# Prefetch of the later modulation weights by one step, a later modulation-row set-up, and an early reload of the first three heads' mLSTM output into freed K/uh/ul slots

A Trainium2 kernel in Tile, reviewed for correctness before it was run.

## The reference

~~~python
import math, functools
import jax, jax.numpy as jnp
from jax import lax
import numpy as np
D_MODEL = 1024
BATCH = 1
SEQ = 512
DEPTH = 1
CTX_LEN = 256
GRID_W = 64
M_HEADS = 4
M_WIDTH = D_MODEL
M_HEAD_DIM = M_WIDTH // M_HEADS
CHUNK = 64
H_WIDTH = D_MODEL
HY_ORDER = 2
HY_EMB = 33
HY_BANDS = (HY_EMB - 1) // 2
HY_FILTER_WIDTH = 64
DECAY_TARGET = 1e-2
FAST_DECAY_PCT = 0.3
SLOW_DECAY_PCT = 1.5
SHORT_CONV = 3
D_FF = ((8 * D_MODEL + 3 * 256 - 1) // (3 * 256)) * 256
EPS = 1e-6
NEG = -1e30
K_OFF = 0
V_OFF = M_WIDTH
G_OFF = 2 * M_WIDTH
Q_OFF = G_OFF + 4 * M_HEADS
O_OFF = Q_OFF + M_WIDTH
HY_OFF = O_OFF + M_WIDTH
MG_OFF = HY_OFF + 3 * H_WIDTH
N_IN = MG_OFF + 2 * D_MODEL
R_O = O_OFF - Q_OFF
R_HY = HY_OFF - Q_OFF
R_GM = MG_OFF - Q_OFF
R_GH = R_GM + D_MODEL
kernel_name = "hybrid_mlstm_hyena_diffusion_block"
def rmsnorm(x, g):
    xf = x.astype(jnp.float32)
    y = xf * lax.rsqrt(jnp.mean(xf * xf, axis=-1, keepdims=True) + EPS)
    return (y * g.astype(jnp.float32)).astype(x.dtype)
def seq_conv(u, w, b):
    ch = u.shape[-1]
    y = lax.conv_general_dilated(
        u, w.astype(u.dtype)[:, None, :], window_strides=(1,),
        padding=((SHORT_CONV // 2, SHORT_CONV // 2),),
        dimension_numbers=("NWC", "WIO", "NWC"), feature_group_count=ch)
    return y + b.astype(u.dtype)
def grid_conv(u, w, b, rows):
    bsz, n, ch = u.shape
    return seq_conv(u.reshape(bsz * rows, GRID_W, ch), w, b).reshape(bsz, n, ch)
def to_heads(u):
    bsz, n, _ = u.shape
    return u.reshape(bsz, n, M_HEADS, M_HEAD_DIM).transpose(0, 2, 1, 3)
def flip(u):
    return jnp.flip(u, axis=2)
def project_kvg(h, lp, conv_fn):
    f32 = jnp.float32
    p = h @ lp["w_in"][:, :Q_OFF] + lp["b_in"][:Q_OFF]
    k = jax.nn.silu(conv_fn(p[..., K_OFF:V_OFF], lp["kq_conv_w"][:, :M_WIDTH], lp["kq_conv_b"][:M_WIDTH]))
    kh = to_heads(k.astype(f32)) * (M_HEAD_DIM ** -0.5)
    vh = to_heads(p[..., V_OFF:G_OFF].astype(f32))
    bsz, n, _ = h.shape
    g = p[..., G_OFF:Q_OFF].astype(f32).reshape(bsz, n, 4, M_HEADS).transpose(2, 0, 3, 1)
    lg = (g[0], jax.nn.log_sigmoid(g[1]), g[2], jax.nn.log_sigmoid(g[3]))
    return kh, vh, lg
def mlstm_final_state(k, v, log_i, log_f):
    b = jnp.cumsum(log_f, axis=-1)
    b_end = b[..., -1]
    logw = b_end[..., None] - b + log_i
    m = jnp.maximum(b_end, jnp.max(logw, axis=-1))
    w = jnp.exp(logw - m[..., None])
    C = jnp.einsum("bhsv,bhsk->bhvk", w[..., None] * v, k)
    n = jnp.einsum("bhs,bhsk->bhk", w, k)
    return C, n, m
def mlstm_chunkwise(q, k, v, log_i, log_f, C0, n0, m0):
    bsz, nh, n, dh = q.shape
    nc = n // CHUNK
    def split(u):
        return jnp.moveaxis(u.reshape(u.shape[:2] + (nc, CHUNK) + u.shape[3:]), 2, 0)
    tril = jnp.tril(jnp.ones((CHUNK, CHUNK), dtype=bool))
    def step(carry, blk):
        C, nv, m = carry
        qb, kb, vb, ib, fb = blk
        b = jnp.cumsum(fb, axis=-1)
        logD = jnp.where(tril, b[..., :, None] - b[..., None, :] + ib[..., None, :], NEG)
        inter = b + m[..., None]
        m_t = jnp.maximum(inter, jnp.max(logD, axis=-1))
        s = jnp.einsum("bhtd,bhsd->bhts", qb, kb) * jnp.exp(logD - m_t[..., None])
        a = jnp.exp(inter - m_t)
        num = jnp.einsum("bhts,bhsd->bhtd", s, vb) + a[..., None] * jnp.einsum("bhvk,bhtk->bhtv", C, qb)
        den = jnp.sum(s, axis=-1) + a * jnp.einsum("bhk,bhtk->bht", nv, qb)
        hb = num / jnp.maximum(jnp.abs(den), jnp.exp(-m_t))[..., None]
        m_new = m_t[..., -1]
        w = jnp.exp(b[..., -1:] - b + ib - m_new[..., None])
        decay = jnp.exp(b[..., -1] + m - m_new)
        C = decay[..., None, None] * C + jnp.einsum("bhsv,bhsk->bhvk", w[..., None] * vb, kb)
        nv = decay[..., None] * nv + jnp.einsum("bhs,bhsk->bhk", w, kb)
        return (C, nv, m_new), hb
    _, hs = lax.scan(step, (C0, n0, m0), (split(q), split(k), split(v), split(log_i), split(log_f)))
    return jnp.moveaxis(hs, 0, 2).reshape(bsz, nh, n, dh)
def zero_state(bsz):
    f32 = jnp.float32
    return (jnp.zeros((bsz, M_HEADS, M_HEAD_DIM, M_HEAD_DIM), f32),
            jnp.zeros((bsz, M_HEADS, M_HEAD_DIM), f32),
            jnp.zeros((bsz, M_HEADS), f32))
def context_states(kh, vh, lg):
    li_f, lf_f, li_b, lf_b = lg
    st_f = mlstm_final_state(kh, vh, li_f, lf_f)
    st_b = mlstm_final_state(flip(kh), flip(vh), flip(li_b), flip(lf_b))
    return st_f, st_b
def head_norm(hh, g):
    mu = jnp.mean(hh, axis=-1, keepdims=True)
    var = jnp.mean(jnp.square(hh - mu), axis=-1, keepdims=True)
    y = (hh - mu) * lax.rsqrt(var + EPS)
    bsz, _, n, _ = hh.shape
    return y.transpose(0, 2, 1, 3).reshape(bsz, n, M_WIDTH) * g.astype(jnp.float32)
def hyena_spectra(n, lp):
    f32 = jnp.float32
    t = jnp.linspace(0.0, 1.0, n, dtype=f32)[:, None]
    bands = jnp.linspace(1e-4, HY_BANDS - 1, HY_BANDS, dtype=f32)
    ang = (2.0 * math.pi / n) * jnp.arange(n, dtype=f32)[:, None] * bands[None, :]
    z = jnp.concatenate([t, jnp.cos(ang), -jnp.sin(ang)], axis=-1)
    fr = lp["hy_freq"].astype(f32)
    a = jnp.sin(fr * (z @ lp["hy_w1"].astype(f32) + lp["hy_b1"].astype(f32)))
    a = jnp.sin(fr * (a @ lp["hy_w2"].astype(f32) + lp["hy_b2"].astype(f32)))
    a = jnp.sin(fr * (a @ lp["hy_w3"].astype(f32) + lp["hy_b3"].astype(f32)))
    window = jnp.exp(-t[:, :, None, None] * jnp.abs(lp["hy_decay"].astype(f32)))
    k = (a @ lp["hy_w4"].astype(f32)).reshape(n, HY_ORDER, 2, H_WIDTH) * window
    kf, kb = k[:, :, 0], k[:, :, 1]
    circ = jnp.concatenate([kf[:1] + kb[:1], kf[1:], jnp.zeros_like(kf[:1]), kb[:0:-1]], axis=0)
    return jnp.fft.rfft(jnp.moveaxis(circ, 1, 0), axis=1)
def fftconv(u, k_spec):
    n = u.shape[1]
    U = jnp.fft.rfft(u, n=2 * n, axis=1)
    return jnp.fft.irfft(U * k_spec, n=2 * n, axis=1)[:, :n]
def hyena(v, gates, spec, skip):
    z = v
    for o in range(HY_ORDER):
        z = gates[o] * (fftconv(z, spec[o]) + skip[o].astype(jnp.float32) * z)
    return z
def mixer(h, kh, vh, lg, st_f, st_b, lp, conv_fn, spec):
    f32 = jnp.float32
    p = h @ lp["w_in"][:, Q_OFF:] + lp["b_in"][Q_OFF:]
    q = jax.nn.silu(conv_fn(p[..., :R_O], lp["kq_conv_w"][:, M_WIDTH:], lp["kq_conv_b"][M_WIDTH:]))
    o = jax.nn.sigmoid(p[..., R_O:R_HY]).astype(f32)
    hy = conv_fn(p[..., R_HY:R_GM], lp["hy_conv_w"], lp["hy_conv_b"]).astype(f32)
    gm = jax.nn.sigmoid(p[..., R_GM:R_GH])
    gh = jax.nn.sigmoid(p[..., R_GH:])
    qh = to_heads(q.astype(f32))
    li_f, lf_f, li_b, lf_b = lg
    h_f = mlstm_chunkwise(qh, kh, vh, li_f, lf_f, *st_f)
    h_b = flip(mlstm_chunkwise(flip(qh), flip(kh), flip(vh), flip(li_b), flip(lf_b), *st_b))
    hm = head_norm(h_f + h_b, lp["m_norm_g"]) * o
    hv, hx1, hx2 = jnp.split(hy, 3, axis=-1)
    hh = hyena(hv, (hx1, hx2), spec, lp["hy_skip"])
    y = gm * (hm.astype(h.dtype) @ lp["w_pm"]) + gh * (hh.astype(h.dtype) @ lp["w_ph"])
    return y @ lp["w_out"]
def swiglu(h, w1, w3, w2):
    return (jax.nn.silu(h @ w1) * (h @ w3)) @ w2
def setup_inputs(seed: int = 0) -> dict:
    key = jax.random.key(seed)
    ks = iter(jax.random.split(key, 48))
    f32 = jnp.float32
    def nrm(shape, scale):
        return jax.random.normal(next(ks), shape, f32) * scale
    def uni(shape, lo, hi):
        return jax.random.uniform(next(ks), shape, f32, lo, hi)
    def gain(shape):
        return 1.0 + nrm(shape, 0.02)
    L = DEPTH
    D = D_MODEL
    b_in = jnp.concatenate([
        nrm((L, G_OFF), 0.02),
        nrm((L, M_HEADS), 0.1), uni((L, M_HEADS), 3.0, 6.0),
        nrm((L, M_HEADS), 0.1), uni((L, M_HEADS), 3.0, 6.0),
        nrm((L, N_IN - Q_OFF), 0.02)], axis=-1)
    decay_lo = -math.log(DECAY_TARGET) / SLOW_DECAY_PCT
    decay_hi = -math.log(DECAY_TARGET) / FAST_DECAY_PCT
    return {
        "x": nrm((BATCH, SEQ, D), 1.0),
        "c": nrm((BATCH, D), 1.0),
        "ctx": nrm((BATCH, CTX_LEN, D), 1.0),
        "c_ctx": nrm((D,), 1.0),
        "w_ada": nrm((L, D, 6 * D), 0.5 * D ** -0.5),
        "b_ada": nrm((L, 6 * D), 0.02),
        "norm1_g": gain((L, D)),
        "w_in": nrm((L, D, N_IN), D ** -0.5),
        "b_in": b_in,
        "kq_conv_w": nrm((L, SHORT_CONV, 2 * M_WIDTH), SHORT_CONV ** -0.5),
        "kq_conv_b": nrm((L, 2 * M_WIDTH), 0.02),
        "m_norm_g": gain((L, M_WIDTH)),
        "hy_conv_w": nrm((L, SHORT_CONV, 3 * H_WIDTH), SHORT_CONV ** -0.5),
        "hy_conv_b": nrm((L, 3 * H_WIDTH), 0.02),
        "hy_w1": nrm((L, HY_EMB, HY_FILTER_WIDTH), HY_EMB ** -0.5),
        "hy_b1": nrm((L, HY_FILTER_WIDTH), 0.02),
        "hy_w2": nrm((L, HY_FILTER_WIDTH, HY_FILTER_WIDTH), HY_FILTER_WIDTH ** -0.5),
        "hy_b2": nrm((L, HY_FILTER_WIDTH), 0.02),
        "hy_w3": nrm((L, HY_FILTER_WIDTH, HY_FILTER_WIDTH), HY_FILTER_WIDTH ** -0.5),
        "hy_b3": nrm((L, HY_FILTER_WIDTH), 0.02),
        "hy_w4": nrm((L, HY_FILTER_WIDTH, HY_ORDER * 2 * H_WIDTH), 0.05 * HY_FILTER_WIDTH ** -0.5),
        "hy_freq": 1.0 + nrm((L, HY_FILTER_WIDTH), 0.1),
        "hy_decay": uni((L, HY_ORDER, 2, H_WIDTH), decay_lo, decay_hi),
        "hy_skip": nrm((L, HY_ORDER, H_WIDTH), 0.5),
        "w_pm": nrm((L, M_WIDTH, D), M_WIDTH ** -0.5),
        "w_ph": nrm((L, H_WIDTH, D), H_WIDTH ** -0.5),
        "w_out": nrm((L, D, D), D ** -0.5),
        "norm2_g": gain((L, D)),
        "ffn_w1": nrm((L, D, D_FF), D ** -0.5),
        "ffn_w3": nrm((L, D, D_FF), D ** -0.5),
        "ffn_w2": nrm((L, D_FF, D), D_FF ** -0.5),
        "final_g": gain((D,)),
    }
def reference(x, c, ctx, c_ctx, w_ada, b_ada, norm1_g, w_in, b_in, kq_conv_w, kq_conv_b,
              m_norm_g, hy_conv_w, hy_conv_b, hy_w1, hy_b1, hy_w2, hy_b2, hy_w3, hy_b3,
              hy_w4, hy_freq, hy_decay, hy_skip, w_pm, w_ph, w_out, norm2_g,
              ffn_w1, ffn_w3, ffn_w2, final_g):
    rows = x.shape[1] // GRID_W
    lat_conv = functools.partial(grid_conv, rows=rows)
    seq_len = x.shape[1]
    ctx_len = ctx.shape[1]
    silu_c = jax.nn.silu(c)
    silu_cc = jax.nn.silu(c_ctx)
    ctx_s = ctx
    for l in range(DEPTH):
        last = l == DEPTH - 1
        lp = {
            "w_in": w_in[l], "b_in": b_in[l], "kq_conv_w": kq_conv_w[l], "kq_conv_b": kq_conv_b[l],
            "m_norm_g": m_norm_g[l], "hy_conv_w": hy_conv_w[l], "hy_conv_b": hy_conv_b[l],
            "hy_w1": hy_w1[l], "hy_b1": hy_b1[l], "hy_w2": hy_w2[l], "hy_b2": hy_b2[l],
            "hy_w3": hy_w3[l], "hy_b3": hy_b3[l], "hy_w4": hy_w4[l], "hy_freq": hy_freq[l],
            "hy_decay": hy_decay[l], "hy_skip": hy_skip[l],
            "w_pm": w_pm[l], "w_ph": w_ph[l], "w_out": w_out[l],
        }
        mod = (silu_c @ w_ada[l] + b_ada[l])[:, None, :]
        sh1, sc1, g1, sh2, sc2, g2 = jnp.split(mod, 6, axis=-1)
        modc = silu_cc @ w_ada[l] + b_ada[l]
        csh1, csc1, cg1, csh2, csc2, cg2 = jnp.split(modc, 6, axis=-1)
        hc = rmsnorm(ctx_s, norm1_g[l]) * (1.0 + csc1) + csh1
        khc, vhc, lgc = project_kvg(hc, lp, seq_conv)
        st_f, st_b = context_states(khc, vhc, lgc)
        h = rmsnorm(x, norm1_g[l]) * (1.0 + sc1) + sh1
        kh, vh, lg = project_kvg(h, lp, lat_conv)
        y = mixer(h, kh, vh, lg, st_f, st_b, lp, lat_conv, hyena_spectra(seq_len, lp))
        if not last:
            zero = zero_state(ctx_s.shape[0])
            yc = mixer(hc, khc, vhc, lgc, zero, zero, lp, seq_conv, hyena_spectra(ctx_len, lp))
            ctx_s = ctx_s + cg1 * yc
            hc2 = rmsnorm(ctx_s, norm2_g[l]) * (1.0 + csc2) + csh2
            ctx_s = ctx_s + cg2 * swiglu(hc2, ffn_w1[l], ffn_w3[l], ffn_w2[l])
        x = x + g1 * y
        h2 = rmsnorm(x, norm2_g[l]) * (1.0 + sc2) + sh2
        x = x + g2 * swiglu(h2, ffn_w1[l], ffn_w3[l], ffn_w2[l])
    return rmsnorm(x, final_g)
_drawn_inputs = setup_inputs
def setup_inputs(seed=0):
    import zlib
    import numpy as np
    out = dict(_drawn_inputs(seed))
    spreads = {}
    factors = {'ctx': 46.024,
     'c_ctx': 24.088,
     'b_ada': 2.894,
     'norm1_g': 8.0,
     'kq_conv_w': 69.869,
     'kq_conv_b': 200.0,
     'm_norm_g': 200.0,
     'hy_conv_b': 8.0,
     'hy_b1': 8.0,
     'hy_b2': 8.0,
     'hy_b3': 8.0,
     'hy_freq': 8.0,
     'hy_decay': 4.983,
     'norm2_g': 31.965,
     'final_g': 19.23}
    for name, (base, spread) in spreads.items():
        noise = np.random.default_rng([zlib.crc32(name.encode()), seed]).standard_normal(out[name].shape)
        drawn = base * np.exp(spread * noise) if base else spread * noise
        out[name] = __import__('jax').numpy.asarray(drawn.astype(out[name].dtype))
    for name, factor in factors.items():
        out[name] = (out[name] * factor).astype(out[name].dtype)
    return out
~~~

## The kernel before

This version passed the check below.

Parts that the change does not touch are left out, as marked.

~~~python
import math
import numpy as np
import concourse.bass as bass
import concourse.tile as tile
from concourse import mybir
F32 = mybir.dt.float32
F32R = mybir.dt.float32r
AF = mybir.ActivationFunctionType
ALU = mybir.AluOpType
PSUM = bass.MemoryType.PSUM
DRAM = bass.MemoryType.DRAM
D = 1024
SEQ = 512
CTX = 256
ROW = 64
NH = 4
DH = 256
DFF = 2816
KT = D // 128
FT = DFF // 128
EPS = 1e-6
NEG = -1e30
EMB = 33
SCRATCH = 8192
FW = 64
OFF_K, OFF_V, OFF_G, OFF_Q = 0, 1024, 2048, 2064
OFF_O = OFF_Q + D
OFF_H = OFF_O + D
OFF_GM = OFF_H + 3 * D
OFF_GH = OFF_GM + D
TWO_PI_HI = 6.28125
TWO_PI_LO = 2.0 * math.pi - 6.28125
MAGIC = 12582912.0
PI_IN = 3.1415925
VECS = [("cc", (KT, 2)), ("negt", (4,)), ("bin", (64,)), ("convw", (40, 3)), ("convb", (40,)), ("bada", (48, 2)),
        ("n1g", (KT, 2)), ("n2g", (KT,)), ("fing", (KT,)), ("mng", (KT,))]
def shape_constants():
# ... lines 38 to 65 left out
    c["sel"] = np.tile(np.concatenate([np.eye(8, dtype=f)] * 2, 0), (8, 1))
    c["mask"] = np.stack([np.where(s > tt, f(NEG), f(0)), np.where(s < tt, f(NEG), f(0))], 1)
    return c
def lay_out(inp):
# ... lines 70 to 81 left out
    c["cc"] = np.stack([a["c"][0], a["c_ctx"]], 1).reshape(KT, 128, 2).transpose(1, 0, 2)
    c["wada"] = a["w_ada"][0][:, 2048:].reshape(D, 32, 128).transpose(1, 2, 0)
    c["crow"] = a["c"]
    w = a["w_ada"][0][:, :2048].reshape(4, 2, 128, 2, 2, 2, 256)
# ... lines 86 to 94 left out
    c["bin"] = cols(b_in[idx])
    wv = w_in[:, OFF_V:OFF_G].reshape(2, 4, 128, NH, 256)
    c["wv"] = wv.transpose(3, 0, 2, 1, 4)
    c["wg"] = w_in[:, OFF_G:OFF_Q].reshape(2, 4, 128, 16).transpose(0, 2, 1, 3)
# ... lines 99 to 136 left out
def build(nc, tc, I, out, dbg=None):
    from contextlib import ExitStack
    st = ExitStack()
    def pool(name, bufs=1, space=None, **kw):
        if space is not None:
            kw["space"] = space
        return tc.tile_pool(name=name, bufs=bufs, **kw)
    P0 = st.enter_context(pool("p0"))
    PW = st.enter_context(pool("pw"))
    psG = st.enter_context(pool("psg", 4, PSUM))
    psH = st.enter_context(pool("psh", 4, PSUM))
    PD = st.enter_context(pool("pd", 1, DRAM))
# ... lines 149 to 152 left out
    PR = [0]
    BUFS = {"hb": 6, "K": 2, "cx2": 2, "wr": 4, "dx": 6, "dy": 6, "st": 3, "s2": 6, "big": 16, "uh": 2, "ul": 2, "hTh": 8, "hTl": 8, "wa": 4}
    HOME = {}
    def T(p, shape, dt=F32, tag=None, bufs=None):
# ... lines 157 to 161 left out
        return p.tile(list(shape), dt, tag=tag or nm, name=nm, **kw)
# ... lines 163 to 169 left out
    def dump(name, ap):
        if dbg is not None and name in dbg:
            dma(dbg[name], ap)
    def load(p, key, shape, tag=None, src=None):
        t = T(p, shape, F32, tag or key)
        dma(t[:], I[key] if src is None else src)
        return t
    def split(hi, lo, x):
        act.activation(hi, x, AF.Copy)
        dve.tensor_sub(lo, x, hi.bitcast(F32))
    def mm3(o, wh, wl, xh, xl, first, last):
        pe.matmul(o, wh, xh, start=first, stop=False)
        pe.matmul(o, wh, xl, start=False, stop=False)
        return pe.matmul(o, wl, xh, start=False, stop=last)
    WMAX = 1088
    def wsplit(src, shape):
        n = int(np.prod(shape[1:]))
        raw = T(PW, [128, WMAX], F32, "wr")
        hi = T(PW, [128, WMAX], F32R, "wh", 4)
        lo = T(PW, [128, WMAX], F32R, "wl", 4)
        def view(t):
            v = t[:, :n]
            return v if len(shape) == 2 else v.rearrange("p (a b) -> p a b", a=shape[1])
        with tc.high_priority(PR[0]):
            if isinstance(src, list):
                for s, sl in src:
                    dma(view(raw)[:, :, sl], s)
            else:
                dma(view(raw), src)
            split(hi[:, :n], lo[:, :n], raw[:, :n])
        return view(hi), view(lo)
    nvec = sum(int(np.prod(v)) for _, v in VECS)
    vecs = T(P0, [128, nvec], F32, "vecs")
# ... lines 203 to 210 left out
    n1g, n2g, fing, mng = (vec[k] for k in ("n1g", "n2g", "fing", "mng"))
    mats = T(P0, [128, 5, 128], F32, "mats")
    ident, flip, upto, since, ones = (mats[:, i] for i in range(5))
    negh = T(P0, [128, 8], F32, "negh")
    gp.memset(negh[:], -0.5)
    mngh = T(P0, [128, KT], F32, "mngh")
    dve.tensor_scalar_mul(mngh[:], mng, 0.5)
    bhalf = T(P0, [128, 64], F32, "bhalf")
    dve.tensor_scalar_mul(bhalf[:], bin_, 0.5)
    modT = T(P0, [128, 6, KT, 2], F32, "modT")
    silc = None
    FT_K, FT_Q, FT_O, FT_H, FT_GM, FT_GH = 0, 8, 16, 24, 48, 56
    CV_K, CV_Q, CV_H = 0, 8, 16
    convm = {}
    def ada_prepare(p):
        nonlocal silc
        silc = T(p, [128, KT, 32], F32, "silc")
        cc = vec["cc"]
        th = T(p, [128, KT, 2], F32, "cth")
        act.activation(th[:], cc, AF.Tanh, scale=0.5)
        cch = T(p, [128, KT, 2], F32, "cch")
        dve.tensor_scalar_mul(cch[:], cc, 0.5)
        dve.memset(silc[:], 0.0)
        dve.scalar_tensor_tensor(silc[:, :, 0:2], th[:], 1.0, cch[:], op0=ALU.add, op1=ALU.mult)
        cb2 = T(p, [128, 40], F32, "cb2")
        dve.tensor_tensor(cb2[:, 0:16], convw[:, 0:16, 1], bin_[:, 0:16], op=ALU.mult)
        dve.tensor_tensor(cb2[:, 16:40], convw[:, 16:40, 1], bin_[:, 24:48], op=ALU.mult)
        dve.tensor_add(cb2[:], cb2[:], convb)
        convm["b"] = cb2
    raws = []
    def ada_slots(p, half):
        def rows(tag, n=2):
            return [T(p, [128, 512], F32, tag)[:] for _ in range(n)]
        slots = [rows("hTh"), rows("hTh"), rows("hTl"), rows("hTl")]
        if half == 0:
            for _ in range(2):
                k = T(p, [128, 4, 512], F32, "K")
                slots += [[k[:, 0], k[:, 1]], [k[:, 2], k[:, 3]]]
        else:
            for t in ("dih", "dil", "gx1"):
                k = T(p, [128, 2, 512], F32, t, 1)
                slots.append([k[:, 0], k[:, 1]])
            slots.append(rows("cx2"))
        return slots
    def ada_load(p, half, slots):
        units = {}
        for kp in range(KT // 2):
            for a in range(2):
                if half == 0 and (kp, a) == W0:
                    dma(raws[0][:, :1024].rearrange("p (a b) -> p a b", a=KT), I["win"][FT_Q])
                u = slots.pop(0)
                for b in range(2):
                    dma(u[b], I["wada1"][half, kp, a, :, 2 * b : 2 * b + 2].rearrange("p a b -> p (a b)"))
                    for kk in range(2):
                        units[2 * kp + kk, 2 * a + b] = u[b][:, 256 * kk : 256 * kk + 256]
        return units
    def ada_first(p, half, units, tag):
        ps = bank()
        for k in range(KT):
            for g in range(4):
                m = pe.matmul(
                    ps[32 * g : 32 * g + 32, :256], silc[:, k, :], units[k, g], start=bool(k == 0), stop=bool(k == KT - 1)
                )
            if k < KT - 1:
                yield m.ins
        rows = T(p, [128, 512], F32, tag)
        copy = act.activation(rows[:, :256], ps[:, :256], AF.Copy)
        pt = bank()
        for j in range(2):
            mark = pe.transpose(pt[:, 128 * j : 128 * j + 128], rows[:, 128 * j : 128 * j + 128], ident)
        fs = slice(4 * half, 4 * half + 4)
        o = modT[:, 0:2, fs].rearrange("p a (b j) r -> p a b j r", b=2)
        i = pt[:, :256].rearrange("p (j a b r) -> p a b j r", j=2, a=2, b=2)[:, :, :, :, 0:2]
        b = bada[:, 0:16].rearrange("p (a k) r -> p a k r", a=2)[:, :, fs].rearrange("p a (b j) r -> p a b j r", b=2)
        for x in range(2):
            for y in range(2):
                dve.tensor_tensor(o[:, x, y], i[:, x, y], b[:, x, y], op=ALU.add)
        m = dve.scalar_tensor_tensor(amod[:, fs], modT[:, 1, fs], 1.0, n1g[:, fs], op0=ALU.add, op1=ALU.mult)
        yield mark.ins, m.ins, copy.ins
    def ada_later(first, last):
        for j in range(first, last):
            w = T(PW, [128, WMAX], F32, "wr")[:, :D]
            dma(w, I["wada"][j])
            s = modT[:, 2 + j // KT, j % KT, 0:1]
            dve.scalar_tensor_tensor(w, w, 1.0, crow[:], op0=ALU.mult, op1=ALU.mult, accum_out=s)
            if j % KT == KT - 1:
                m = modT[:, 2 + j // KT, :, 0]
                dve.tensor_tensor(m, m, bada[:, 16 + j - KT + 1 : 16 + j + 1, 0], op=ALU.add)
            yield
    def ada_row():
        th = T(PW, [128, WMAX], F32, "wr")[:, :D]
        dma(crow[:], I["crow"].broadcast_to([128, D]))
        act.activation(th, crow[:], AF.Tanh, scale=0.5)
        dve.tensor_scalar_mul(crow[:], crow[:], 0.5)
        dve.scalar_tensor_tensor(crow[:], th, 1.0, crow[:], op0=ALU.add, op1=ALU.mult)
    def rms_bcast(sums, nblk, pbank, p, tag):
        v = T(PW, [128, 8], F32, "rv", 2)
        for i, c in enumerate(sums if isinstance(sums, list) else [sums]):
            dve.tensor_scalar(v[:, i : i + c.shape[-1]], c, 1.0 / D, EPS, op0=ALU.mult, op1=ALU.add)
        r = T(PW, [128, 8], F32, "rr", 2)
        gp.tensor_tensor(r[:, :nblk], v[:, :nblk], negh[:, :nblk], op=ALU.pow)
        for b in range(nblk):
            pe.matmul(pbank[:, 128 * b : 128 * b + 128], r[:, b : b + 1].broadcast_to([128, 128]), ident, start=True, stop=True)
    def sq_sums(acc, x, k, nblk, p, tag, ps=None):
        n = 128 * nblk
        if k == 0:
            act.activation(acc[:, :n], x, AF.Square)
        else:
            sq = T(p, [128, 512], F32, tag)
            act.activation(sq[:, :n], x, AF.Square)
            dve.tensor_add(acc[:, :n], acc[:, :n], sq[:, :n])
        if k == KT - 1:
            for b in range(nblk):
                pe.matmul(ps[:, b : b + 1], acc[:, 128 * b : 128 * b + 128], ones[:, 0:1], start=True, stop=True)
    def filter_network(p, net):
        zT, w1, w2 = net[: 2 * EMB, :256], net[: 2 * EMB, 256:384], net[:, 384:512]
        w3, vec = net[:, 512:768].rearrange("p (a b) -> p a b", a=2), net[:, 768:772]
        F = T(p, [128, 4, SEQ], F32, "hb")
        x = zT
        for i in range(3):
            ps = bank()
            n = SEQ // 2
            if i < 2:
                pe.matmul(ps[:, :n], (w1, w2)[i], x, start=True, stop=True)
            else:
                for j in range(2):
                    pe.matmul(ps[:, n * j : n * j + n], w3[:, j], x, start=True, stop=True)
                n = SEQ
            u, k, y = F[:, 0, :n], F[:, 1, :n], F[:, 2 + i % 2, :n]
            dve.tensor_scalar(u, ps[:, :n], vec[:, i : i + 1], vec[:, 3:4], op0=ALU.add, op1=ALU.mult)
            dve.tensor_scalar(k, u, 1.0 / (2.0 * math.pi), MAGIC, op0=ALU.mult, op1=ALU.add)
            dve.tensor_scalar_sub(k, k, MAGIC)
            dve.scalar_tensor_tensor(u, k, -TWO_PI_HI, u, op0=ALU.mult, op1=ALU.add)
            dve.scalar_tensor_tensor(u, k, -TWO_PI_LO, u, op0=ALU.mult, op1=ALU.add)
            dve.tensor_scalar(u, u, PI_IN, -PI_IN, op0=ALU.min, op1=ALU.max)
            yield
            act.activation(y, u, AF.Sin)
            x = y
        stack = T(p, [128, SEQ], F32R, "astack", 1)
        tmp = T(p, [128, SEQ], F32R, "s2")
        act.activation(stack[:FW], x[:FW], AF.Copy)
        act.activation(tmp[FW:], x[FW:], AF.Copy)
        dve.tensor_sub(stack[FW:], x[FW:], tmp[FW:].bitcast(F32))
        yield stack
    def spectrum_load(p, o, c):
        dec, skip = spectrum_vectors(p, o, c)
        act.activation(dec[:], dec[:], AF.Abs)
        return dec, skip, wsplit(I["hw4"][o, c].rearrange("p f n -> p (f n)"), [128, 512])
    def spectrum_vectors(p, o, c):
        dec = T(p, [128, 512], F32, "fd", 1)
        dma(dec[:], I["hdec"][o, c].rearrange("a f n -> a (f n)").broadcast_to([128, 512]))
        skip = T(p, [1, 256], F32, "fs", 1)
        dma(skip[:], I["hskip"][o, c])
        return dec, skip
    def filter_spectrum(p, pk, stack, negt, tabs, o, c, loaded):
        th, tl = tabs
        dec, skip, (w4h, w4l) = loaded
        kk = T(p, [128, 4, 2, 256], F32, "hb")
        for r in range(4):
            win = kk[:, r].rearrange("p f n -> p (f n)")
            act.activation(win, dec[:], AF.Exp, scale=negt[:, r : r + 1])
            ps = bank()
            lhs = stack[:, 128 * r : 128 * r + 128]
            pe.matmul(ps[:], lhs, w4h, start=True, stop=False)
# ... lines 375 to 379 left out
        dve.tensor_add(sd[0:1, 0, 0], sd[0:1, 0, 0], skip[:])
        yield
        sh = T(p, [128, 2, 4, 256], F32R, "hb")
        sl = T(p, [128, 2, 4, 256], F32R, "hb")
        for i in range(2):
            split(sh[:, i], sl[:, i], sd[:, i])
        yield
        def acc(o_, terms):
            for i, (t, s, r) in enumerate(terms):
                mm3(o_, th[:, t], tl[:, t], sh[:, s, r], sl[:, s, r], i == 0, i == len(terms) - 1)
        def cosr(r):
# ... lines 391 to 410 left out
        K = T(pk, [128, 2, 4, 256], F32, "K")
# ... lines 412 to 415 left out
    def long_conv(p, uh, ul, K, tabs, inv, mid, lag):
        th, tl = tabs
        ih, il = inv
        F = [None] * 4
        ee = T(p, [128, 4, 2, 256], F32, "hb")
        flat = ee[:].rearrange("p e r n -> p e (r n)")
        for a, b in ((0, 2), (1, 3)):
            F = []
            for r in (b, a):
                f = bank()
                for i in range(2):
                    mm3(f[:, 256 * i : 256 * i + 256], th[:, 2 * r + i], tl[:, 2 * r + i], uh[:, r], ul[:, r], True, True)
                F.append(f)
            fs = flat[:, 2 * a + 1]
# ... lines 430 to 432 left out
        X = T(p, [128, 2, 4, 256], F32, "hb")
# ... lines 434 to 445 left out
        Y = T(p, [128, 2, 4, 256], F32, "hb")
        dve.tensor_sub(Y[:, 0], t1[:, 0], t1[:, 1])
        dve.tensor_add(Y[:, 1], t2[:, 0], t2[:, 1])
        PM = T(p, [128, 2, 2, 2, 256], F32, "hb")
        dve.tensor_add(PM[:, 0], Y[:, :, 0:2], Y[:, :, 2:4])
        dve.tensor_sub(PM[:, 1], Y[:, :, 0:2], Y[:, :, 2:4])
        G = T(p, [128, 4, 2, 256], F32, "hb")
        P_, R_ = PM[:, 0, :, 0], PM[:, 0, :, 1]
        M_, S_ = PM[:, 1, :, 0], PM[:, 1, :, 1]
# ... lines 455 to 474 left out
        return ys
    def gemm(ps, wh, wl, xh, xl, n, ks=range(KT)):
        for k in ks:
            m = mm3(ps[:, :n], wh[:, k], wl[:, k], xh[k][:, :n], xl[k][:, :n], k == 0, k == KT - 1)
        tails.append(m.ins)
# ... lines 480 to 517 left out
    od = T(PD, [128, KT, SEQ], F32, "od")
    vd = T(PD, [128, NH, 6, 256], F32, "vd")
    hmd = T(PD, [128, KT, SEQ], F32, "hmd")
    y2d = T(PD, [128, KT, SEQ], F32, "y2d")
    gates = T(P0, [128, 6, 16], F32, "gates")
    bgb = T(P0, [128, 16], F32, "bgb")
    dma(bgb[:], I["bg"].broadcast_to([128, 16]))
    NV = 258
    def v_weights(h):
        w = 272 if h == 0 else 256
        parts = []
        for kh in range(2):
            src = [(I["wv"][h, kh], slice(0, 256))]
            if h == 0:
                src.append((I["wg"][kh], slice(256, 272)))
            parts.append(wsplit(src, [128, 4, w]))
        return parts
    def v_head(p, h, parts):
# ... lines 536 to 539 left out
        for b0 in range(0, 6, per):
            ps = bank(psG)
            for j in range(per):
                b = b0 + j
                src, tb = (hT, b) if b < 4 else (hcT, b - 4)
                tk = slice(128 * tb, 128 * tb + 128)
                o = ps[:, 256 * j : 256 * j + w]
                for k in range(KT):
                    wh, wl = (z[:, k % 4] for z in parts[k // 4])
                    xh, xl = src[0][k][:, tk], src[1][k][:, tk]
                    pe.matmul(o, xh, wh, start=bool(k == 0), stop=False)
                    pe.matmul(o, xh, wl, start=False, stop=False)
# ... lines 552 to 594 left out
    G = {}
    def gate_math(p):
# ... lines 597 to 630 left out
        L = ps[:, 0:48].rearrange("p (b d h) -> p b d h", b=6, d=2)
# ... lines 632 to 638 left out
        LF, B = lb[:, 0], lb[:, 1]
# ... lines 640 to 685 left out
        R = S([14, 2, 4], "rt")
# ... lines 687 to 719 left out
    def target_rows():
        rr = T(PM_, [128, 512], F32R, "rrow")
        for q, (g0, n) in enumerate(((0, 4), (4, 4), (8, 3), (11, 3))):
            pr = bank()
            for j in range(n):
# ... lines 725 to 727 left out
    PIECE = (
# ... lines 729 to 763 left out
    def load_head(h):
        kh, kl = (T(PT, [128, 2048], F32R, "K")[:, :1536].rearrange("p (a b) -> p a b", a=2) for _ in range(2))
        qh, ql = T(PT, [128, 2, SEQ], F32R, "uh"), T(PT, [128, 2, SEQ], F32R, "ul")
        def staged(src, n, hi, lo, a=None):
            t = T(PW, [128, WMAX], F32, "wr")[:, :n]
            if a:
                t = t.rearrange("p (a b) -> p a b", a=a)
            dma(t, src)
            split(hi, lo, t)
        staged(qd[:, 2 * h : 2 * h + 2], 2 * SEQ, qh[:], ql[:], 2)
        if h == 0:
            fill(next(cf))
        for i in range(2):
            staged(kd[:, 2 * h + i], SEQ + CTX, kh[:, i], kl[:, i])
        if h == 0:
            fill(next(cf))
        Vh, Vl = T(PM_, [128, 6, NV], F32R, "vh"), T(PM_, [128, 6, NV], F32R, "vl")
        gp.memset(Vh[:, :, 256:257].bitcast(F32), 1.0)
# ... lines 782 to 803 left out
    def values(h, d, W, V, den, hs):
        (wh, wl), (Vh, Vl) = W, V
        for t in range(4):
            ps = bank(psG)
            src = [4, 5] + [s for s in range(4) if (s <= t if d == 0 else s >= t)]
            for j, s in enumerate(src):
                b = t - PIECE[d][s][0]
                m = mm3(ps[:, :NV], piece(wh, d, s)[:, b], piece(wl, d, s)[:, b], Vh[:, s], Vl[:, s], j == 0, j == len(src) - 1)
            tails.append(m.ins)
            dn = den[:, d, t : t + 1]
# ... lines 814 to 830 left out
    def head_out(h, hs):
# ... lines 832 to 835 left out
        for i in range(2):
# ... lines 837 to 840 left out
            dve.scalar_tensor_tensor(hg[:], o[:], 1.0, hg[:], op0=ALU.add, op1=ALU.mult)
            store(hmd[:, 2 * h + i], hg[:])
    P1 = ExitStack()
    PT = st.enter_context(pool("pt"))
    HOME.update({t: PT for t in ("hTh", "hTl", "K", "uh", "ul", "s2")})
    amod = T(P0, [128, KT, 2], F32, "amod")
    PH = P1.enter_context(pool("ph"))
# ... lines 848 to 853 left out
    fl = T(PH, [128, 10, 128], F32R, "dfl", 1)
    def tables(key, hi, lo, n):
        for j in range(0, n, 8):
            m = min(8, n - j)
            raw = T(PW, [128, WMAX], F32, "wr")
            v = raw[:, : 128 * m].rearrange("p (a b) -> p a b", a=m)
            dma(v, I[key][:, j : j + m])
            split(hi[:, j : j + m], lo[:, j : j + m], v)
    def spectrum(o, c, loaded=None):
        return filter_spectrum(PH, PH, stack, negt, (fh, fl), o, c, loaded or spectrum_load(PH, o, c))
    xt, cxt = [], []
    network = filter_network(PH, net)
    next(network)
    xt, cxt = [], []
    sums = bank()
    ax_, ac_ = T(PH, [128, 512], F32, "s2"), T(PH, [128, 512], F32, "s2")
    for q in range(4):
        t = T(PH, [128, 2, SEQ], F32, ("uh", "ul")[q % 2])
        dma(t[:], I["xT"][:, 2 * q : 2 * q + 2])
        for j in range(2):
# ... lines 874 to 882 left out
    def ahead(n):
        for _ in range(n):
            m = next(ada)
        return m
    for k in range(KT):
        sq_sums(ax_, xt[k], k, 4, PH, "s2", sums)
    next(network)
    ahead(AH[0])
    xb = bank()
    rms_bcast(sums[:, :4], 4, xb, PH, "s2")
    next(network)
    ahead(AH[1])
    for k in range(4):
        dve.tensor_tensor(xt[k], xt[k], xb[:], op=ALU.mult)
    early = []
    def early_split(i):
        raw, *hl = [
            v[:, :1024].rearrange("p (a b) -> p a b", a=KT) for v in (raws[i], T(PW, [128, WMAX], F32R, "wh", 4), T(PW, [128, WMAX], F32R, "wl", 4))
        ]
        first = act.activation(hl[0], raw, AF.Copy).ins
        early.append(hl)
        yield first
        dve.tensor_sub(hl[1], raw, hl[0].bitcast(F32))
    e0 = early_split(0)
    with tc.issue_after(next(e0)):
        tr, am, copy = ahead(8 - AH[0] - AH[1])
    with tc.issue_after(am):
# ... lines 910 to 920 left out
    hT = ([], [])
    def modulate(x, hi, lo, k, i, on_act):
        a_, b_ = amod[:, k, i : i + 1], modT[:, 0, k, i : i + 1]
        high = act.activation(hi, x, AF.Identity, bias=b_, scale=a_).ins
        t = x if on_act else T(PH, [128, 512], F32, "s2")[:, : x.shape[-1]]
        if on_act:
            act.activation(t, x, AF.Identity, bias=b_, scale=a_)
        else:
            dve.tensor_scalar(t, x, a_, b_, op0=ALU.mult, op1=ALU.add)
        return high, dve.tensor_sub(lo, t, hi.bitcast(F32)).ins
    def modulated(p):
        for k in range(4 * p, 4 * p + 4):
            for i, t in enumerate(("hTh", "hTl")):
                hT[i].append(T(PT, [128, SEQ], F32R, t))
            low = modulate(xt[k], hT[0][k][:], hT[1][k][:], k, 0, XA[p])
        return low
# ... lines 937 to 942 left out
    with tc.issue_after(high), tc.issue_after(low):
        list(early_split(1))
        stack = next(network)
        act.activation(dec[:], dec[:], AF.Abs)
        w4s = T(PH, [128, 2, 512], F32R, "hb")
# ... lines 948 to 953 left out
    for i in range(AQ):
        part(i, 0)
    next(sp0)
    ada = ada_first(PH, 1, units[1], "s2")
    tr, am, copy = ahead(8)
# ... lines 959 to 966 left out
    with tc.issue_after(high), tc.issue_after(low):
        part(0, 1)
        csums, cb_ = bank(), bank()
        for k in range(KT):
            sq_sums(ac_, cxt[k], k, 2, PH, "s2", csums)
        next(sp0)
        part(1, 1)
        rms_bcast(csums[:, :2], 2, cb_, PH, "s2")
# ... lines 975 to 986 left out
    def fetch(o, c):
        K = T(PH, [128, 2, 4, 256], F32, "K")
        dma(K[:], Kd[:, o, c])
        return K
    later = ada_later(0, 3 * KT)
    def background():
        next(later, None)
    open_spectrum = []
    def next_spectrum(between=None):
# ... lines 996 to 1000 left out
        if sp:
            open_spectrum.append(spectrum(*sp.pop(0)))
            next(open_spectrum[0])
            next(open_spectrum[0])
    for h in range(NH):
        v_head(PH, h, v_weights(h))
        PR[0] = 600
        if h:
            q_late(PH, h - 1)
        next_spectrum()
    q_late(PH, NQ - 1)
    tables("dfti", ih, il, 8)
    for ft in range(KT):
        k_tile(PH, ft)
        if ft % 2 == 0:
            next_spectrum(gate_math if ft == 0 else None)
    fills = []
    B0, BF, LAG = 0, ((2, 1, 2), (2, 2, 1), (2, 2, 1), (2, 4, 1)), (0, 0)
    CF = (2, 1, 0, 1, 1, 1)
    for i in range(KT):
        if i >= NQ:
            fills.append(lambda i=i: q_tile(PH, i))
        fills.append(lambda i=i: gate_tile(PH, FT_O + i, od[:, i]))
    for ft, i in ((FT_GH, 1), (FT_GM, 0)):
        for k in range(KT):
            fills.append(lambda ft=ft, i=i, k=k: gate_tile(PT, ft + k, gmd[:, i, k]))
    def fill(n):
        for _ in range(n):
            if fills:
                fills.pop(0)()
    def signal(c):
        u = (T(PH, [128, 4, 256], F32R, "uh"), T(PH, [128, 4, 256], F32R, "ul"))
        g1 = T(PH, [128, 4, 256], F32, "gx1", 1)
        def finish(which, i, cv):
            sl = slice(128 * i, 128 * i + 128)
            with behind():
                tk = to_tokens(cv)
            if which == 0:
                split(u[0][:, :, sl], u[1][:, :, sl], tk)
            else:
                act.activation(g1[:, :, sl], tk, AF.Copy)
        last = None
        for which in range(2):
            for i in range(2):
                cv = hy_tile(PH, hT, which, 2 * c + i, "s2")
                if last:
                    finish(*last)
                last = which, i, cv
        return (u, g1), lambda: finish(*last)
    nxt, end = signal(0)
    fill(B0)
    end()
    for c in range(4):
        u, g1 = nxt
        x2 = []
        def mid0():
            fill(BF[c][0])
            x2.extend(hy_tile(PH, hT, 2, 2 * c + i, "s2", "cx2") for i in range(2))
        def mid1():
            ahead.append(signal(c + 1) if c < 3 else None)
            fill(BF[c][1])
        ahead = []
        ys = long_conv(PH, u[0], u[1], fetch(0, c), (fh, fl), (ih, il), mid0, LAG[0])
        z = T(PH, [128, 4, 256], F32, "hb")
        v = (T(PH, [128, 4, 256], F32R, "uh"), T(PH, [128, 4, 256], F32R, "ul"))
        for q in range(2):
            qs = slice(2 * q, 2 * q + 2)
            dve.tensor_tensor(z[:, qs], ys[q][:].rearrange("p (r n) -> p r n", r=2), g1[:, qs], op=ALU.mult)
            split(v[0][:, qs], v[1][:, qs], z[:, qs])
        ys = long_conv(PH, v[0], v[1], fetch(1, c), (fh, fl), (ih, il), mid1, LAG[1])
        y2 = T(PH, [128, 4, 256], F32, "hb")
        for q in range(2):
            act.activation(y2[:, 2 * q : 2 * q + 2], ys[q][:].rearrange("p (r n) -> p r n", r=2), AF.Copy)
        fill(BF[c][2])
        if c < 3:
            nxt, end = ahead[0]
            end()
        with behind():
            for i in range(2):
                ps = bank()
                for r in range(4):
                    pe.transpose(ps[:, 128 * r : 128 * r + 128], y2[:, r, 128 * i : 128 * i + 128], ident)
                g2 = x2[i][:].rearrange("p (m r) -> p m r", r=4)
                dve.tensor_tensor(g2, ps[:].rearrange("p (r m) -> p m r", r=4), g2, op=ALU.mult)
                store(hhd[:, 2 * c + i], x2[i][:])
    P1.close()
    crow = T(st.enter_context(pool("pc")), [128, D], F32, "crow")
    ada_row()
    cf = iter(CF)
    PMS = ExitStack()
    PM_ = PMS.enter_context(pool("pm", reuse_waits="tile"))
    place(PM_, ("rrow", [128, 512]), ("mask", [128, 256]), ("identr", [128, 128]), ("sel", [128, 8]), ("selr", [128, 8]),
          ("dy", [128, 1280]), ("dx", [128, 1024]))
    def reload(src, hi, lo):
        xs = ([], [])
        for k in range(KT):
            t = scr()
            dma(t[:], src[:, k])
            xs[0].append(hi())
            xs[1].append(lo())
            split(xs[0][-1][:], xs[1][-1][:], t[:])
        return xs
    def scr():
        return T(PT, [128, SEQ], F32, "s2")
    def slots(tag, dt=F32R):
        return lambda: T(PT, [128, SEQ], dt, tag)
    def ph_tiles():
        hh = reload(hhd, slots("hTh"), slots("hTl"))
        for d in range(KT):
            wh, wl = wsplit(I["wph"][d], [128, KT, 128])
            ps = bank(psG)
            gemm(ps, wh, wl, hh[0], hh[1], SEQ)
            g = scr()
            dma(g[:], gmd[:, 1, d])
            dve.scalar_tensor_tensor(g[:], g[:], 1.0, ps[:], op0=ALU.add, op1=ALU.mult)
            store(y2d[:, d], g[:])
            background()
            yield
    fill(next(cf))
    heads = {0: load_head(0)}
    sel = T(PM_, [128, 8], F32R, "sel")
    selr = load(PM_, "sel", [128, 8], "selr")
    act.activation(sel[:], selr[:], AF.Copy)
    mask = T(PM_, [128, 2, 128], F32R, "mask")
    maskr = load(PM_, "mask", [128, 2, 128], "s2")
    act.activation(mask[:], maskr[:], AF.Copy)
    identr = T(PM_, [128, 128], F32R, "identr")
    act.activation(identr[:], ident, AF.Copy)
    target_rows()
    def start(h):
        L = heads.get(h) or load_head(h)
        return L, [decay(h, d) for d in range(2)]
    L, Dm = start(0)
    fill(next(cf))
    weigh(0, L[0], L[1], Dm)
    fill(next(cf))
    W = [halves(Dm[d]) for d in range(2)]
    fill(next(cf))
    while fills:
        fill(1)
    ph = ph_tiles()
    PHN = ((1, 0), (1, 1), (1, 1), (0, 0))
    done = []
    def beside(h, i):
        for _ in range(PHN[h][i]):
            next(ph)
    def late(_=None):
        if done:
            with behind():
                head_out(*done.pop())
    for h in range(NH):
        nxt = start(h + 1) if h + 1 < NH else None
        den = T(PM_, [128, 2, 4], F32, "den", 2)
        hs = T(PM_, [128, 4, 256], F32, "hs", 2)
        values(h, 0, W[0], L[2], den, hs)
        late(hs)
        beside(h, 0)
        if nxt:
            weigh(h + 1, nxt[0][0], nxt[0][1], nxt[1])
        values(h, 1, W[1], L[2], den, hs)
        if nxt:
            Wn = [halves(nxt[1][d]) for d in range(2)]
        beside(h, 1)
        head_norm(hs)
        done.append((h, hs))
        if nxt:
            L, W = nxt[0], Wn
    next(ph)
    late()
    for _ in ph:
        pass
    PMS.close()
    PF = st.enter_context(pool("pf", reuse_waits="tile"))
    BUFS["big"] = 36
    g1h = T(P0, [128, KT], F32, "g1h")
    g2h = T(P0, [128, KT], F32, "g2h")
    am2 = T(P0, [128, KT], F32, "am2")
    def big(dt=F32R):
        return T(PF, [128, SEQ], dt, "big")
    def half(t, hf):
        return t[:, 256 * hf : 256 * hf + 256]
    hm = reload(hmd, big, big)
    y = ([], [])
    for d in range(KT):
        wh, wl = wsplit(I["wpm"][d], [128, KT, 128])
        ps = bank(psG)
        gemm(ps, wh, wl, hm[0], hm[1], SEQ)
        g = scr()
        dma(g[:], gmd[:, 0, d])
        t = scr()
        dma(t[:], y2d[:, d])
        dve.scalar_tensor_tensor(g[:], g[:], 1.0, ps[:], op0=ALU.add, op1=ALU.mult)
        dve.tensor_add(g[:], g[:], t[:])
        y[0].append(big())
        y[1].append(big())
        split(y[0][-1][:], y[1][-1][:], g[:])
        background()
    dve.tensor_scalar_mul(g1h[:], modT[:, 2, :, 0], 0.5)
    def out_tile(ps, n, d, g, c0, x, xo, acc):
        sl = slice(c0, c0 + n)
        dve.scalar_tensor_tensor(xo[:, sl], ps[:, :n], g[:, d : d + 1], x[:, sl], op0=ALU.mult, op1=ALU.add)
        sq = acc if d == 0 else scr()
        act.activation(sq[:, sl], xo[:, sl], AF.Square)
        if 0 < d < KT - 1:
            dve.tensor_add(acc[:, sl], acc[:, sl], sq[:, sl])
        return sq
    def half_rms(acc, sq, hf):
        cols = []
        for b in range(2):
            sl = slice(256 * hf + 128 * b, 256 * hf + 128 * b + 128)
            s_ = bank()[:, 0:1]
            pe.matmul(s_, acc[:, sl], ones[:, 0:1], start=True, stop=False)
            pe.matmul(s_, sq[:, sl], ones[:, 0:1], start=False, stop=True)
            cols.append(s_)
        rb = bank()
        rms_bcast(cols, 2, rb, PF, "s2")
        return rb
    xq = [T(PT, [128, 4, SEQ], F32, "K") for _ in range(2)]
    x1, xr = [v[:, i] for v in xq for i in range(4)], []
    acc1 = scr()
    LAST = 3
    for d in range(KT):
        xr.append(scr())
        dma(xr[-1][:], I["xT"][:, d])
        if d < KT - LAST:
            wh, wl = wsplit(I["wout"][d], [128, KT, 128])
            ps = bank(psG)
            gemm(ps, wh, wl, y[0], y[1], SEQ)
            out_tile(ps, SEQ, d, g1h, 0, xr[d], x1[d], acc1)
            background()
    for _ in range(LAST):
        background()
    dve.scalar_tensor_tensor(am2[:], modT[:, 4, :, 0], 1.0, n2g, op0=ALU.add, op1=ALU.mult)
    ws = [wsplit(I["wout"][d], [128, KT, 128]) for d in range(KT - LAST, KT)]
    h2 = ([slots("hTh")() for _ in range(KT)], [slots("hTl")() for _ in range(KT)])
    for hf in range(2):
        for d in range(KT - LAST, KT):
            wh, wl = ws[d - KT + LAST]
            ps = bank(psG)
            gemm(ps, wh, wl, [half(t, hf) for t in y[0]], [half(t, hf) for t in y[1]], 256)
            sq = out_tile(ps, 256, d, g1h, 256 * hf, xr[d], x1[d], acc1)
        rb = half_rms(acc1, sq, hf)
        for k in range(KT):
            t = scr()
            sh = modT[:, 3, k, 0:1]
            dve.scalar_tensor_tensor(t[:, :256], half(x1[k], hf), am2[:, k : k + 1], rb[:, :256], op0=ALU.mult, op1=ALU.mult)
            act.activation(half(h2[0][k], hf), t[:, :256], AF.Identity, bias=sh)
            dve.scalar_tensor_tensor(half(h2[1][k], hf), t[:, :256], sh, half(h2[0][k], hf).bitcast(F32), op0=ALU.add, op1=ALU.subtract)
    ff = ([], [])
    later = ada_later(3 * KT, 4 * KT)
    lead = {}
    jobs = [("w1", 0), ("w3", 0), ("w1", 1)]
    wlead = [wsplit(I[n][f], [128, KT, 128]) for n, f in jobs]
    for hf in range(2):
        for (n, f), (wh, wl) in zip(jobs, wlead):
            if hf == 0:
                lead[n, f] = bank(psG)
            gemm(half(lead[n, f], hf), wh, wl, [half(t, hf) for t in h2[0]], [half(t, hf) for t in h2[1]], 256)
    def up(n, f):
        if (n, f) in lead:
            return lead[n, f]
        wh, wl = wsplit(I[n][f], [128, KT, 128])
# ... lines 1263 to 1265 left out
    for f in range(FT):
# ... lines 1267 to 1272 left out
        if f < 4:
            pair = T(PT, [128, 2, SEQ], F32R, ("uh", "ul")[f % 2])
            hl = pair[:, 0], pair[:, 1]
        else:
            hl = big(), big()
        for i in range(2):
            ff[i].append(hl[i])
        split(hl[0][:], hl[1][:], t[:])
        background()
    dve.tensor_scalar_mul(g2h[:], modT[:, 5, :, 0], 0.5)
    acc2 = scr()
# ... lines 1284 to 1308 left out
def kernel(**inputs):
# ... lines 1310 to 1313 left out
    aps = {k: nc.dram_tensor(f"in_{k}", v.shape, F32, kind="ExternalInput").ap() for k, v in arrays.items()}
    o = nc.dram_tensor("out_y", (128, KT, SEQ), F32, kind="ExternalOutput").ap()
# ... lines 1316 to 1321 left out
~~~

## The change

The change takes DMA latency off the critical path around the last mLSTM head. `ada_later` loads the next `wada` block one step before it is multiplied, with one extra `background()` to prime it, and `ada_row()` moves behind the first head's score work. During the last head, `hmd` blocks 0 to 5 are reloaded and split into the K, uh and ul slots that head 3's keys and queries no longer need. Only blocks 6 and 7 are then reloaded into `big` tiles before the `wpm` product.

~~~diff
--- before.py
+++ after.py
@@ -287,11 +287,18 @@
                 dve.tensor_tensor(o[:, x, y], i[:, x, y], b[:, x, y], op=ALU.add)
         m = dve.scalar_tensor_tensor(amod[:, fs], modT[:, 1, fs], 1.0, n1g[:, fs], op0=ALU.add, op1=ALU.mult)
         yield mark.ins, m.ins, copy.ins
     def ada_later(first, last):
-        for j in range(first, last):
+        def wada(j):
             w = T(PW, [128, WMAX], F32, "wr")[:, :D]
             dma(w, I["wada"][j])
+            return w
+        nxt = wada(first)
+        yield
+        for j in range(first, last):
+            w = nxt
+            if j + 1 < last:
+                nxt = wada(j + 1)
             s = modT[:, 2 + j // KT, j % KT, 0:1]
             dve.scalar_tensor_tensor(w, w, 1.0, crow[:], op0=ALU.mult, op1=ALU.mult, accum_out=s)
             if j % KT == KT - 1:
                 m = modT[:, 2 + j // KT, :, 0]
@@ -1084,17 +1091,16 @@
                 dve.tensor_tensor(g2, ps[:].rearrange("p (r m) -> p m r", r=4), g2, op=ALU.mult)
                 store(hhd[:, 2 * c + i], x2[i][:])
     P1.close()
     crow = T(st.enter_context(pool("pc")), [128, D], F32, "crow")
-    ada_row()
     cf = iter(CF)
     PMS = ExitStack()
     PM_ = PMS.enter_context(pool("pm", reuse_waits="tile"))
     place(PM_, ("rrow", [128, 512]), ("mask", [128, 256]), ("identr", [128, 128]), ("sel", [128, 8]), ("selr", [128, 8]),
           ("dy", [128, 1280]), ("dx", [128, 1024]))
-    def reload(src, hi, lo):
+    def reload(src, hi, lo, ks=range(KT)):
         xs = ([], [])
-        for k in range(KT):
+        for k in ks:
             t = scr()
             dma(t[:], src[:, k])
             xs[0].append(hi())
             xs[1].append(lo())
@@ -1133,13 +1139,15 @@
     L, Dm = start(0)
     fill(next(cf))
     weigh(0, L[0], L[1], Dm)
     fill(next(cf))
+    ada_row()
     W = [halves(Dm[d]) for d in range(2)]
     fill(next(cf))
     while fills:
         fill(1)
     ph = ph_tiles()
+    background()
     PHN = ((1, 0), (1, 1), (1, 1), (0, 0))
     done = []
     def beside(h, i):
         for _ in range(PHN[h][i]):
@@ -1153,8 +1161,16 @@
         den = T(PM_, [128, 2, 4], F32, "den", 2)
         hs = T(PM_, [128, 4, 256], F32, "hs", 2)
         values(h, 0, W[0], L[2], den, hs)
         late(hs)
+        if h == NH - 1:
+            sp_ = [T(PT, [128, 2048], F32R, "K") for _ in range(2)]
+            parts_ = [[v[:, 512 * j : 512 * j + 512] for j in range(4)] for v in sp_]
+            for i, tag in enumerate(("uh", "ul")):
+                v = T(PT, [128, 2, SEQ], F32R, tag)
+                parts_[i] += [v[:, 0], v[:, 1]]
+            its = [iter(v) for v in parts_]
+            hm = reload(hmd, lambda: next(its[0]), lambda: next(its[1]), range(6))
         beside(h, 0)
         if nxt:
             weigh(h + 1, nxt[0][0], nxt[0][1], nxt[1])
         values(h, 1, W[1], L[2], den, hs)
@@ -1178,9 +1194,10 @@
     def big(dt=F32R):
         return T(PF, [128, SEQ], dt, "big")
     def half(t, hf):
         return t[:, 256 * hf : 256 * hf + 256]
-    hm = reload(hmd, big, big)
+    rest = reload(hmd, big, big, range(6, KT))
+    hm = hm[0] + rest[0], hm[1] + rest[1]
     y = ([], [])
     for d in range(KT):
         wh, wl = wsplit(I["wpm"][d], [128, KT, 128])
         ps = bank(psG)
~~~

## The check

The check is the build for the chip, then a run in the instruction-level simulator with its race detector on. The run must end, and the outputs must be finite and agree with the reference within bounds. The ways it can end:

A. it passes
B. a data race: two accesses to the same memory (SBUF, PSUM or DRAM) that nothing orders, a PSUM bank conflict among them
C. a semaphore race: a wait that different increments can meet, or an increment or clear that is not ordered with a wait and can change what the wait sees
D. deadlock or hang: instructions wait on each other for ever, whether the build finds the cycle, the simulator stops, or the run times out
E. NaN or inf turns up in an output or on the way
F. wrong values: finite, but they differ from the reference by more than the check allows
G. a read of memory that was never written or still holds another tile's data, or an access out of bounds
H. the build refuses the kernel: no space, an operand or instruction that the hardware rules do not allow, or a check of the builder such as low-precision accumulation
I. the chip stops the program with an error

## The review, before the run

**Step counts of `ada_later`.** The generator now yields once after the first load, so 24 blocks need 25 steps.
- The calls are 1 after `ph = ph_tiles()`, 8 in `ph_tiles`, 8 in the `wpm` loop, 5 in the `wout` loop (`d < KT - LAST`) and 3 in `for _ in range(LAST)`. That makes 25.
- `g1h` reads `modT[:, 2]`, which needs j = 7. That is step 9, reached at the end of `ph_tiles`.
- `am2` reads `modT[:, 4]`, which needs j = 23. That is step 25, the call just before it. The margin is zero but the count is exact.
- `modT[:, 3]` is complete at step 17.
- The second generator needs 9 steps and the FFN loop gives 22 before `g2h`.

**`crow` before use.** `ada_row()` now stands after `weigh(0, ...)` but before the priming `background()`. The first multiply by `crow` is one step later still. No earlier `background()` call exists. The queued `fills` are tile products and do not read `crow`.

**"wr" slots (4).** A prefetched block stays live from one `background()` to the next, and two blocks are live briefly.
- Between two calls there can be a `load_head` (at least three staged tiles) plus a `wsplit`, so more than four "wr" tiles may pass.
- Slots need not rotate in strict order. The version that passed already holds `acc1` and `xr[5..7]` in the six "s2" slots across more than six later `scr()` tiles.
- At least two "wr" slots keep circulating. The releasing `scalar_tensor_tensor` depends only on its own DMA, `crow` and `modT`, never on a later "wr" tile, so no cycle forms.

**Which `hmd` blocks exist at the reload.** At h = 3, `late(hs)` pops `(2, hs)` and runs `head_out(2)`, whose `store(hmd[:, 2 * h + i], hg[:])` fills blocks 4 and 5. Heads 0 and 1 were stored in trips 1 and 2. `range(6)` is therefore exactly what has been written. Head 3 is stored by the last `late()`, before `rest = reload(hmd, big, big, range(6, KT))`. DMA queue order alone would not order store and load (the Trainium skill, "DMA: Bandwidth & Descriptors"). `hmd` is a tracked DRAM tile, and the old reload relied on that same read-after-write tracking.

**K, uh and ul reuse.** Head 3's keys and queries are last read by `weigh(h + 1, ...)` in trip 2. Trip 3 has `nxt` None, and `values` reads `W` and `L[2]`, not the keys or queries.
- The two `sp_` tiles take both K slots after that release. uh and ul have two slots each and one tile of each is taken.
- The next K users are the `xq` tiles, first written in `out_tile` of the `wout` loop, after every `wpm` product.
- The next uh/ul users are the FFN pairs with `f < 4`. All of these waits point backwards in program order.

**Least trusted place: "s2" during trip 3.** Six reload tiles wait on `head_out(2)`, which is placed under `behind()`, whose body is not shown. If it ties that work to the latest recorded matmul, that matmul belongs to `values(3, 0)`, already traced. Later "s2" users queue after the reload, and nothing the reload needs comes after it.

**Shapes and views.** Each list has 4 slices of a 2048-wide K tile plus 2 rows of uh or ul, giving 6 of [128, 512].
- `xs[0][-1][:]` applied to a view already occurs with `pair[:, 0]` in the FFN.
- `gemm` slices `xh[k][:, :n]`, which works on views.
- The joined lists hold 8 entries in k order, and every slice is fully written before it is read.
- F32R tiles are still written by `split`.

**Space and banks.** No tag, size or slot count grows, and "big" demand beside `y` falls from 32 to 20 of 36. PSUM use is untouched.

**Numerics.** The same operations run on the same values. Only placement and time change.

Chances: A 0.91, B 0.01, C 0.01, D 0.03, E 0.005, F 0.01, G 0.01, H 0.01, I 0.005.
Forecast: A

## The result

The version passed the check. It also gave the right result on a Trainium2 chip.

## An earlier try

An earlier version of this change read memory that it had not written, or went out of bounds:

~~~text
RuntimeError: Attempt to read data for sbuf tensor modT_6_78 (id: 11) accessed memory that's partially uninitialized
~~~

From that version to this one:

~~~diff
--- before.py
+++ after.py
@@ -1140,18 +1140,19 @@
     fill(next(cf))
     weigh(0, L[0], L[1], Dm)
     fill(next(cf))
     ada_row()
     W = [halves(Dm[d]) for d in range(2)]
     fill(next(cf))
     while fills:
         fill(1)
     ph = ph_tiles()
+    background()
     PHN = ((1, 0), (1, 1), (1, 1), (0, 0))
     done = []
     def beside(h, i):
         for _ in range(PHN[h][i]):
             next(ph)
     def late(_=None):
         if done:
             with behind():
                 head_out(*done.pop())
~~~

## Which parts matter

Each of these was run through the same check:

- the change without its part at lines 291 to 294 (from `for j in range(first, last):`) of the kernel before: passed the check
- the change without its part at lines 1088 to 1088 (from `ada_row()`) of the kernel before: passed the check

## Why

**The step count is where this change is tight.** The new `ada_later` loads a block and yields before it multiplies anything. Block j is therefore multiplied on call j + 2, and 24 blocks (j = 0 to 23) need 25 calls. The calls before `am2` are:
- 1 from the added `background()`
- 8 in `ph_tiles`
- 8 in the `wpm` loop
- 5 in the `wout` loop, under `if d < KT - LAST`
- 3 in `for _ in range(LAST)`

That is exactly 25.

The earlier try lacked only the added `background()`, so it made 24 calls and stopped after j = 22. Block 23 was loaded but never multiplied, so `modT[:, 4, 7, 0]` stayed unwritten. The add of `bada`, guarded by `if j % KT == KT - 1`, was also skipped for plane 4.

`am2` reads `modT[:, 4, :, 0]`, seven columns written and one not. This fits the message "partially uninitialized" for `modT_6_78`. The message does not name the reading line, but by the count no other read qualifies:
- Plane 2 needs 9 calls and had 16 before `g1h`.
- Plane 3 needs 17 and had 24 before its reader.
- Plane 5, in the second generator, needs 9 and has 22 before `g2h`.
- Planes 0 and 1 come from `ada_first`, which the change does not touch.

Nothing in Python reports the shortfall. `next(later, None)` ignores a call too many, and rebinding `later` drops an unfinished generator.

The run with the old generator body passed, although it makes 25 calls for 24 steps. An extra call is therefore harmless and a missing one is fatal.

**`crow`.** `ada_row()` now precedes the first `background()` in code order, and the first multiply by `crow` comes one call later. One run left out only the removal of the early `ada_row()`, so by the part named both calls stood, writing the same values. It passed, so the removal is not needed for correctness. The early call alone with the new generator was not run, though in code order it also precedes every multiply. Putting the call after the first multiply would make that multiply read an unwritten `crow` (not run).

**"wr" slots.** One prefetched block holds one of four slots between two calls, and a second is taken just before the first is released. The releasing `scalar_tensor_tensor` needs only its own DMA, `crow` and `modT`. It can run without any later "wr" tile, and the passing build shows that no slot cycle arises. How much deeper the prefetch could go is not run.

**`hmd`.** Head outputs lag one trip. In trip h = 3, `late(hs)` emits `head_out(2)`, which stores blocks 4 and 5 through `store(hmd[:, 2 * h + i], hg[:])`. Blocks 0 to 3 were stored in trips 1 and 2, so `range(6)` covers exactly what has been written. The last `late()` stores blocks 6 and 7 before `range(6, KT)` is read. Reading all eight blocks in trip 3, or moving the reload above `late(hs)`, would place reads before their writes (not run).

**K, uh and ul slots.** Head 3's keys and queries are passed to `weigh(h + 1, ...)` in trip 2, and `values` in trip 3 is passed `W` and `L[2]`, not those tiles. The next writers come after the `wpm` products that read the reloaded data: `xq` in the `wout` loop and the `f < 4` pairs in the FFN loop. Every wait points back in code order.

**Not settled.** No run tests the `hmd` reload by itself; its safety rests on reading the code and on the passes of the versions that contain it. The body of `behind()` is not printed. No timing is shown, so any gain is unproven.

## On a chip

The check's race detector covers DRAM, so its pass already speaks for an order between the `hmd` stores and the DMAs that reload them. On silicon that order has to come from a wait on the store's completion semaphore, since the Trainium skill ("DMA: Bandwidth & Descriptors") says a shared queue does not order two DMAs. The reported right result on a Trainium2 chip agrees with the ordering being in place. Nothing shown says whether the version is faster there.

## The review in hindsight

The forecast of A was right. The step that decided it was counting the generator's steps against its callers: "The calls are 1 after `ph = ph_tiles()`, 8 in `ph_tiles`, 8 in the `wpm` loop, 5 in the `wout` loop" and 3 more, closed with "The margin is zero but the count is exact". The earlier try, one call short, failed with an uninitialised read of `modT`, just what that count predicts.

The `hmd` step also holds: it followed the one-trip lag through `done` to show that `range(6)` matches the stored blocks.

The ranking is worth a second look, though it was not wrong: the count could be settled from the printed code, and the body of `behind()` could not. The review called "s2" in trip 3 the least trusted place, while its own zero-margin count was the place where a version of this change actually broke. The "wr" argument rested on slots not rotating strictly, supported by how the earlier version already used "s2". The passing build agrees with that.

## What to carry to other kernels

When a generator that is stepped from scattered places gains a priming yield, count its steps again and add up every caller up to each reader of its results. The run one call short here left part of a tile unwritten, while the run with one call too many passed. A `next(gen, None)` hides a call too many, and dropping an unfinished generator hides a call too few, so Python reports neither while the kernel is traced and the count has to be checked against the code.
